# A change to a kernel

A Trainium2 kernel in raw Bass. Each change is traced through the code before it is run; then its result is given, and at the end why.

## The inputs

From the reference program:

~~~python
D_MODEL = 1024
BATCH = 1
SEQ = 256
DEPTH = 1
EPS = 1e-6
CHUNK = 128
SSD_INNER = D_MODEL
SSD_HEADDIM = 64
SSD_HEADS = SSD_INNER // SSD_HEADDIM
SSD_GROUPS = 2
SSD_STATE = 128
SSD_CONV = 4
SSD_CONV_DIM = SSD_INNER + 2 * SSD_GROUPS * SSD_STATE
LRU_WIDTH = D_MODEL
LRU_BLOCKS = 4
LRU_BLOCK = LRU_WIDTH // LRU_BLOCKS
LRU_CONV = 4
LRU_C = 8.0
RET_HEADS = 4
RET_QK_DIM = D_MODEL // (2 * RET_HEADS)
RET_V_DIM = D_MODEL // RET_HEADS
RET_WIDTH = RET_HEADS * RET_V_DIM
ROPE_BASE = 10000.0
FFN_DIM = 3 * D_MODEL
FFN_CONV = 3
N_BRANCHES = 3
IN_SPLITS = (SSD_INNER, SSD_CONV_DIM, SSD_HEADS, LRU_WIDTH, LRU_WIDTH,
             RET_HEADS * RET_QK_DIM, RET_HEADS * RET_QK_DIM, RET_WIDTH, RET_WIDTH,
             N_BRANCHES * D_MODEL)
IN_PROJ_DIM = sum(IN_SPLITS)
DEPTH_2 = 2
CTX_LEN = 256
GRID_W = 64
CONV_W = D_MODEL // 4
CONV_K = 31
MLSTM_DH = 64
MLSTM_W = D_MODEL // 4
MLSTM_HEADS = MLSTM_W // MLSTM_DH
MLSTM_CHUNK = 64
DIFF_DH = 64
Q_BLOCK = 128
def setup_inputs(seed=0):
    out = dict(first_inputs(seed))
    for name, value in second_inputs(seed + 1).items():
        if name != "x":
            out[name + "_2"] = value
    return out
def setup_inputs(seed=0):
    import zlib
    import numpy as np
    out = dict(_drawn_inputs(seed))
    spreads = {}
    factors = {'ssd_conv_b': 3.247,
     'ssd_norm': 4.365,
     'lru_b_a': 8.0,
     'lru_b_i': 8.0,
     'norm_ffn': 3.254,
     'ffn_conv_b': 4.229,
     'norm1_g_2': 5.349,
     'norm2_g_2': 4.538,
     'conv_b_2': 7.593,
     'conv_ln_g_2': 8.0,
     'conv_ln_b_2': 8.0,
     'mlstm_norm_g_2': 8.0,
     'diff_norm_g_2': 7.104,
     'final_g_2': 2.966}
    for name, (base, spread) in spreads.items():
        noise = np.random.default_rng([zlib.crc32(name.encode()), seed]).standard_normal(out[name].shape)
        drawn = base * np.exp(spread * noise) if base else spread * noise
        out[name] = jnp.asarray(drawn.astype(out[name].dtype))
    for name, factor in factors.items():
        out[name] = (out[name] * factor).astype(out[name].dtype)
    return out
~~~

## The kernel

This version passes the check below. Parts that the changes do not touch are left out, as marked.

~~~python
import math
from contextlib import ExitStack
import numpy as np
import concourse.bass as bass
from concourse import mybir
F32 = mybir.dt.float32
F32R = mybir.dt.float32r
U32 = mybir.dt.uint32
ALU = mybir.AluOpType
ACT = mybir.ActivationFunctionType
AX = mybir.AxisListType
P = 128
D = 1024
KT = D // P
# ... lines 15 to 22 left out
RET_H = 4
LRU_O = 8
ML_H, ML_D = 4, 64
DF_H = 4
CONV_K = 31
PEER_H, TOPK, NK = 8, 16, 128
LAYERS = 2
# ... lines 30 to 46 left out
SMALL, N_SMALL = small_columns()
# ... lines 48 to 60 left out
def shape_tables():
# ... lines 62 to 97 left out
    gamma = np.log(1.0 - np.exp2(-5.0 - np.arange(RET_H)))
# ... lines 99 to 126 left out
def build(nc, x, smalls, consts, mix_tables, tables, axial, w_in1, w_lru, w_br, w_o1, w_f1, w_f2, ada, w_in2,
          w_out2, w_q2, keys2, peer_u, peer_v, out):
    ctx = ExitStack()
    with ctx:
        def sb(name, shape):
            return ctx.enter_context(nc.sbuf_tensor(name, shape, F32))
# ... lines 133 to 138 left out
        H, H_r = pair_of("H", [P, KT, 2, T])
# ... lines 140 to 144 left out
        MODS = sb("MODS", [P, LAYERS, 48, 2])
        cond = H[:, 2, 0, :].rearrange("p (a b) -> p a b", b=32)
        arena_at = (nc.sbuf_base + 31) // 32 * 32
        arena = sb("arena", [P, n_arena])
        bank = [ctx.enter_context(nc.psum_tensor(f"bank{i}", [P, 512], F32)) for i in range(8)]
        w_ready = [ctx.enter_context(nc.semaphore(f"w_ready{i}")) for i in range(NS)]
        blocks_done = ctx.enter_context(nc.semaphore("blocks_done"))
# ... lines 152 to 154 left out
        def sm(name):
            o, n = SMALL[name]
            return SM[:, o:o + n]
        def mx(name):
            o, n = MIX[name]
            return MT[:, o:o + n]
        ident = cc("ident")
# ... lines 162 to 176 stand in the diff
                order += [(peer_u[l], i) for i in range(NK)]
                order += [(peer_v[l], i) for i in range(NK)]
        issued = [0]
        used = [0]
        def stream(sp, count):
            end = min(used[0] + count + NS, len(order))
            n = issued[0]
            while n < end:
                w, i = order[n]
                run = 1
                while n + run < end and order[n + run][0] is w and order[n + run][1] == i + run:
                    run += 1
                if n >= NS and run >= 4 * NS:
                    times = run // NS
                    with sp.Fori(0, times) as it:
                        for u in range(NS):
                            sp.wait_ge(blocks_done, it * NS + (n + u - NS + 1))
                            sp.dma_start(ring[:, (n + u) % NS, :], w[it * NS + (i + u)]).then_inc(w_ready[(n + u) % NS], 16)
                    n += times * NS
                else:
                    if n >= NS:
                        sp.wait_ge(blocks_done, n - NS + 1)
                    sp.dma_start(ring[:, n % NS, :], w[i]).then_inc(w_ready[n % NS], 16)
                    n += 1
            issued[0] = n
        def arrived(pe, n, it=None):
            value = 16 * (n // NS + 1)
            pe.wait_ge(w_ready[n % NS], value if it is None else it * 16 + value)
        def col(n, kt, width=P):
            return ring[:, n % NS, kt * width:(kt + 1) * width]
        def product(pe, n, out_ap, rhs, it=None):
# ... lines 208 to 210 left out
            mm.then_inc(blocks_done, 1)
        def high(act, n0, m, a_hi):
            arrived(act, n0 + m)
            if m >= NH:
                act.wait_ge(blocks_done, n0 + m - NH + 1)
            act.activation(ring_hi[:, m % NH, :], ring[:, (n0 + m) % NS, :], ACT.Copy).then_inc(a_hi, 1)
# ... lines 217 to 221 left out
        def product3(pe, n0, m, lows, o, x_hi, x_lo):
# ... lines 223 to 229 left out
            mm.then_inc(blocks_done, 1)
        def turn(pe, k, rows_, o, kept, turned):
            pe.wait_ge(kept, k + 1)
            for j in range(4):
                mm = pe.matmul(o[:, 8 * k + 2 * j:8 * k + 2 * j + 2], rows_[:, k % 2, j * P:(j + 1) * P], cc("gather"),
                               start=True, stop=True)
            mm.then_inc(turned, 1)
        def modulate(pe, n, k, acc, rows_, o, kept, turned):
            if k >= len(acc):
                pe.wait_ge(kept, k - len(acc) + 1)
            for g in range(4):
                arrived(pe, n + g)
                for e in range(2):
                    q = 2 * (g % 2) + e
                    mm = pe.matmul(acc[k % len(acc)][32 * q:32 * q + 32, :], cond[:, 2 * g + e, :],
                                   ring[:, (n + g) % NS, e * 512:(e + 1) * 512], start=(g < 2), stop=(g >= 2))
                mm.then_inc(blocks_done, 1)
            if k:
                turn(pe, k - 1, rows_, o, kept, turned)
        def keep_row(eng, n, k, acc, rows_, kept, turned):
            eng.wait_ge(blocks_done, n + 4)
            if k >= 2:
                eng.wait_ge(turned, k - 1)
            dst, src = rows_[:, k % 2, :], acc[k % len(acc)][:, :]
            copy = eng.activation(dst, src, ACT.Copy) if eng is nc.scalar else eng.tensor_copy(dst, src)
            copy.then_inc(kept, 1)
        def keep_modulation(dve, l, o, first, count):
            dve.tensor_tensor(MODS[:, l, first:first + count, :], o[:, 0:2 * count].rearrange("p (a b) -> p a b", b=2),
                              sm(f"ada_b{l}")[:, first:first + count].unsqueeze(2).to_broadcast([P, count, 2]), ALU.add)
# ... lines 259 to 274 left out
        def rms_phase(jobs, parts=None):
            with Phase("squares", "sums", "inverse", "roots", "v_chain", "normed", "shifted", "highs") as (
                    block, squares, sums, inverse, roots, v_chain, normed, shifted, highs):
# ... lines 278 to 281 left out
                def _(sp):
                    stream(sp, 0)
                @block.scalar
                def _(act):
# ... lines 286 to 290 left out
                    for j in range(len(jobs)):
                        act.wait_ge(inverse, j + 1)
                        act.activation(rs[:, j % 2, :], rs[:, j % 2, :], ACT.Sqrt).then_inc(roots, 1)
                        if parts is not None:
                            for kt in range(KT):
                                act.wait_ge(normed if jobs[j][3] is None else shifted, KT * j + kt + 1)
                                act.activation(parts(j, kt)[0], jobs[j][1](kt), ACT.Copy).then_inc(highs, 1)
# ... lines 298 to 306 left out
                def _(dve):
                    link = linker(dve, v_chain)
# ... lines 309 to 342 left out
        def column(name, first=0):
# ... lines 344 to 375 left out
        n0 = used[0]
        with Phase("tables_in", "by_act", "by_dve", "a_chain", "v_chain", "dt_soft", "a_hi", "p_lo") as (
# ... lines 378 to 395 left out
            def _(dve):
                link = linker(dve, v_chain)
                link(dve.memset(one_row, 1.0))
                dve.wait_ge(blocks_done, n0 + 1)
                dve.tensor_scalar(dtT, bank[0][0:SSD_H, 0:T], sm("dt_bias")[0:SSD_H], None, ALU.add).then_inc(by_dve, 1)
                for b in range(1, 21):
                    _, dst, i = kinds[b]
                    w, bias, nb = (("ssd_conv_w", "ssd_conv_b", 12) if dst is xbc else ("lru_conv_w", "lru_conv_b", 8))
                    y, ps = dst[:, i, :], bank[b % 4]
                    dve.wait_ge(blocks_done, n0 + b + 1)
# ... lines 406 to 418 left out
            def _(act):
# ... lines 420 to 426 left out
                act.activation(acsT, acsT, ACT.Ln, bias=1.0).then_inc(dt_soft, 1)
                for b in range(85):
# ... lines 429 to 433 left out
                    if evac[b] == "act":
                        act.wait_ge(blocks_done, n0 + b + 1)
# ... lines 436 to 446 left out
        ada_rows = H[:, 0:2, :, :].rearrange("p k s t -> p k (s t)")
        n0 = used[0]
        with Phase("v_pad", "a_cond", "small_t", "xs_t", "cb_ps", "bc_ps", "y_ps", "yt_ps", "v_small", "v_xs", "v_cb", "v_seg",
# ... lines 450 to 456 left out
            def _(pe):
# ... lines 458 to 479 left out
                for h in range(SSD_H):
                    if h + 1 < SSD_H:
                        broadcast(h + 1)
                    if h == 0:
                        pe.wait_ge(v_cb, 2)
                        pe.wait_ge(a_cond, 1)
# ... lines 486 to 506 left out
            def _(act):
                act.wait_ge(v_pad, 1)
                act.activation(cond[:, :, 0:2], sm("cond").rearrange("p (a b) -> p a b", b=2), ACT.Silu).then_inc(a_cond, 1)
                for h in range(SSD_H):
                    if 2 <= h < 14:
                        keep_row(act, n0 + 4 * (h - 2), h - 2, [bank[5]], ada_rows, kept, turned)
# ... lines 513 to 515 left out
                for t in range(TT):
                    for c in range(2):
                        act.activation(y_tok[:, t, c * 512:(c + 1) * 512], bank[2 * t + c][:, :],
                                       ACT.Copy).then_inc(a_ytok, 1)
            @block.vector
            def _(dve):
                link = linker(dve, v_chain)
                dve.memset(cond, 0.0).then_inc(v_pad, 1)
# ... lines 524 to 528 left out
                for t in range(TT):
                    dve.wait_ge(xs_t, t + 1)
                    for c in range(2):
                        dve.tensor_tensor(
                            xs_tok[:, t, c * 512:(c + 1) * 512].rearrange("p (h e) -> p h e", e=SSD_P),
                            bank[2 * t + c][:, :].rearrange("p (h e) -> p h e", e=SSD_P),
                            dt_tok[:, t, c * 8:(c + 1) * 8].unsqueeze(2).to_broadcast([P, 8, SSD_P]),
# ... lines 536 to 554 left out
                for b in range(8):
                    dve.wait_ge(yt_ps, b + 1)
                    dve.scalar_tensor_tensor(xbc[:, b, :], xbc[:, b, :], sm("ssd_d")[:, b:b + 1],
                                             bank[4 + 3 * (b % 2)][:, 0:T], ALU.mult, ALU.add).then_inc(v_y, 1)
                dve.wait_ge(turned, 12)
                keep_modulation(dve, 0, bank[6], 0, 48)
                dve.wait_ge(v_y, 8)
                dve.tensor_tensor(xbc[:, 0:8, :], xbc[:, 0:8, :], z_gate, ALU.mult)
        used[0] += 48
        y_ssd = xbc
        A.at = mixer_mark
        rms_phase([(lambda kt: xbc[:, kt, :], lambda kt: xbc[:, kt, :], column("ssd_norm"), None)])
        A.at = mixer_mark
        r_g = A.take(8, T)
        i_g = A.take(8, T)
# ... lines 570 to 587 stand in the diff
                    if o >= 4:
                        pe.wait_ge(a_gates, 2 * (o - 3))
                    for w in range(2):
                        for k in range(2):
                            c = ((o % 4) * 2 + k) * P
                            mm = pe.matmul(bank[o % 4][:, w * T:(w + 1) * T], ring[:, (first + w) % NS, c:c + P],
                                           xl_conv[:, o // 2 * 2 + k, :], start=(k == 0), stop=(k == 1))
                        if o % 4 == 3:
# ... lines 596 to 605 stand in the diff
                lam = sm("lru_lambda")
                link(act.activation(sp_l[:, 0, :], lam, ACT.Abs))
                link(act.activation(sp_l[:, 0, :], sp_l[:, 0, :], ACT.Exp, scale=-1.0))
# ... lines 609 to 615 stand in the diff
                                   bias=sm("lru_b_a")[:, o:o + 1]).then_inc(a_gates, 1)
                    act.activation(i_g[:, o, :], bank[o % 4][:, T:2 * T], ACT.Sigmoid,
                                   bias=sm("lru_b_i")[:, o:o + 1]).then_inc(a_gates, 1)
# ... lines 619 to 625 left out
                for o in range(LRU_O):
                    act.wait_ge(v_u2, o + 1)
                    act.activation(u_t[:, o, :], u_t[:, o, :], ACT.Sqrt).then_inc(a_sqrt, 1)
            @block.vector
            def _(dve):
                link = linker(dve, v_chain)
                dve.wait_ge(a_sp, 1)
                link(dve.tensor_scalar(sp_l[:, 1, :], sm("lru_lambda"), -1.0, 0.0, ALU.mult, ALU.max))
# ... lines 634 to 663 stand in the diff
        tmp = A.take(2, T)
        sc = A.take(2, 384)
# ... lines 666 to 682 stand in the diff
                    if n >= 2:
                        pe.wait_ge(v_rot, n - 1)
                    pe.matmul(bank[n % 2][:, 0:T], mx("rot"), q, start=True, stop=True).then_inc(rot_ps, 1)
                for b in range(8):
                    if b >= 2:
                        pe.wait_ge(a_vt, b - 1)
                    for t in range(TT):
                        mm = pe.transpose(bank[2 + b % 2][:, t * P:(t + 1) * P], v_ret[:, b, t * P:(t + 1) * P], ident)
# ... lines 691 to 701 left out
                for h in range(RET_H):
                    if h + 1 < RET_H:
# ... lines 704 to 707 left out
                    for e in range(2):
                        v = slice((2 * h + e) * P, (2 * h + e + 1) * P)
                        o = bank[h % 2][:, e * T:(e + 1) * T]
# ... lines 711 to 719 stand in the diff
                        pe.wait_ge(v_inv, h - 1)
                    for e in range(2):
                        mm = pe.matmul(bank[4 + h % 2][:, 0:T], ones[:, :], ysq[:, h % 2, e, :], start=(e == 0),
                                       stop=(e == 1))
                    mm.then_inc(norm_ps, 1)
            @block.scalar
            def _(act):
                for b in range(8):
                    act.wait_ge(vt_ps, b + 1)
                    act.activation(v_tok[:, :, b * P:(b + 1) * P],
                                   bank[2 + b % 2][:, 0:T].rearrange("p (t c) -> p t c", t=TT), ACT.Copy).then_inc(a_vt, 1)
                for h in range(RET_H):
                    act.wait_ge(y_ps, h + 1)
                    act.activation(y_ret[:, 2 * h:2 * h + 2, :],
                                   bank[h % 2][:, :].rearrange("p (t c) -> p t c", t=2), ACT.Copy).then_inc(a_y, 1)
                    if h >= 2:
                        act.wait_ge(norm_ps, h - 1)
                    act.wait_ge(a_y, h + 1)
                    act.activation(ysq[:, h % 2, :, :], y_ret[:, 2 * h:2 * h + 2, :], ACT.Square).then_inc(a_sq, 1)
                for h in range(RET_H):
                    act.wait_ge(v_inv, h + 1)
                    act.activation(rs_r[:, h, :], rs_r[:, h, :], ACT.Sqrt).then_inc(a_root, 1)
            @block.vector
            def _(dve):
                link = linker(dve, v_chain)
                for n, (q, name) in enumerate(qk):
                    dve.wait_ge(rot_ps, n + 1)
                    dve.tensor_tensor(tmp[:, n % 2, :], bank[n % 2][:, 0:T], table(name + "_sin"), ALU.mult).then_inc(v_rot, 1)
# ... lines 748 to 765 stand in the diff
                    dve.reciprocal(rs_r[:, h, :], rs_r[:, h, :]).then_inc(v_inv, 1)
                for h in range(RET_H):
                    dve.wait_ge(a_root, h + 1)
# ... lines 769 to 777 stand in the diff
            tm = A.take(T)
            branches = [y_ret, y_lru, y_ssd]
            @block.sync
            def _(sp):
                stream(sp, 24)
# ... lines 783 to 788 left out
            def _(dve):
                link = linker(dve, v_chain)
                for b in range(24):
                    br, d = 2 - b // 8, b % 8
                    dve.wait_ge(blocks_done, n0 + b + 1)
# ... lines 794 to 800 left out
        used[0] += 24
        def residual(n, rhs, gain=None, streams=(1,), kgroups=1):
            n0 = used[0]
            both = len(streams) == 2
            width = 512 if both else T
            with Phase("by_dve") as (block, by_dve):
                @block.sync
                def _(sp):
                    stream(sp, n * kgroups)
                @block.tensor
                def _(pe):
                    for d in range(n):
                        if d >= 4:
                            pe.wait_ge(by_dve, (d - 3) * len(streams))
                        for g in range(kgroups):
# ... lines 816 to 820 left out
                            mm.then_inc(blocks_done, 1)
                @block.vector
                def _(dve):
                    for d in range(n):
                        dve.wait_ge(blocks_done, n0 + (d + 1) * kgroups)
                        for j, s in enumerate(streams):
                            ps = bank[d % 4][:, j * T:(j + 1) * T]
                            if gain is None:
# ... lines 829 to 832 left out
            used[0] += n * kgroups
# ... lines 834 to 837 left out
        n0 = used[0]
        with Phase("v_conv", "a_gelu", "by_dve", "v_chain", "a_hi", "p_lo") as (
                block, v_conv, a_gelu, by_dve, v_chain, a_hi, p_lo):
# ... lines 841 to 865 left out
            def _(dve):
                link = linker(dve, v_chain)
                def up(i):
                    dve.wait_ge(a_gelu, i + 1)
                    dve.wait_ge(blocks_done, n0 + 2 * i + 2)
                    dve.tensor_tensor(f[:, i, :], f[:, i, :], bank[(2 * i + 1) % 6][:, 0:T], ALU.mult).then_inc(by_dve, 1)
                for i in range(FFN_T):
                    y, ps = f[:, i, :], bank[2 * i % 6]
                    w = sm("ffn_conv_w")
                    dve.wait_ge(blocks_done, n0 + 2 * i + 1)
# ... lines 876 to 888 left out
        for l in range(LAYERS):
            last = l == LAYERS - 1
# ... lines 891 to 947 left out
            with Phase("by_act", "by_dve", "padded", "tables_in", "v_tap", "a_hi", "p_lo") as (
# ... lines 949 to 968 left out
                def _(act):
                    for m in range(NH):
                        high(act, n0, m, a_hi)
                    for b, (f, dst, i) in enumerate(kinds):
                        if evac[b] == "act":
                            act.wait_ge(blocks_done, n0 + b + 1)
                            act.activation(dst[:, i, first_of(b):], bank[b % 6][:, first_of(b):], f,
                                           scale=ML_D ** -0.5 if dst is mk else 1.0).then_inc(by_act, 1)
# ... lines 977 to 979 left out
                def _(dve):
                    gb = sm(f"gate_b{l}")
                    dve.wait_ge(blocks_done, n0 + 1)
# ... lines 983 to 985 left out
                    for i in range(2):
                        dve.wait_ge(by_act, i + 1)
                        dve.wait_ge(blocks_done, n0 + 4 + i)
# ... lines 989 to 993 left out
                    for k in range(CONV_K):
                        for i in range(2):
# ... lines 996 to 998 left out
                            if k == 0:
                                dve.tensor_scalar(y, src, tap, sm(f"conv_b{l}")[:, i:i + 1], ALU.mult, ALU.add).then_inc(v_tap, 1)
# ... lines 1001 to 1007 left out
            with Phase("mean_ps", "v_cent", "a_csq", "var_ps", "v_inv", "a_root", "v_norm", "v_chain") as (
# ... lines 1009 to 1013 left out
                def _(dve):
# ... lines 1015 to 1021 left out
                    dve.reciprocal(crs[:, t0:], crs[:, t0:]).then_inc(v_inv, 1)
                    dve.wait_ge(a_root, 1)
# ... lines 1024 to 1036 left out
                def _(act):
# ... lines 1038 to 1040 left out
                    act.wait_ge(v_inv, 1)
                    act.activation(crs[:, t0:], crs[:, t0:], ACT.Sqrt).then_inc(a_root, 1)
# ... lines 1043 to 1071 left out
            with Phase("zeroed", "a_soft", "v_lf", "v_state", "a_en", "tok_ps", "v_tok", "vt_ps", "v_vt", "bc_ps",
# ... lines 1073 to 1086 left out
                def _(act):
# ... lines 1088 to 1090 left out
                    act.activation(Lt, Lt, ACT.Ln, bias=1.0).then_inc(a_soft, 1)
# ... lines 1092 to 1103 left out
                    act.activation(ms, ms, ACT.Sqrt).then_inc(a_root, 1)
# ... lines 1105 to 1148 left out
                def _(dve):
# ... lines 1150 to 1173 left out
                    for h in range(ML_H):
# ... lines 1175 to 1198 left out
                        for d in range(2):
# ... lines 1200 to 1207 left out
                            rb = rec[:, d, a:4].unsqueeze(2).to_broadcast([P, nt, ML_D])
# ... lines 1209 to 1226 left out
                    dve.wait_ge(a_root, 1)
                    dve.tensor_tensor(hv, hv, mv_.unsqueeze(2).to_broadcast([P, 4 * nt, ML_D]), ALU.mult).then_inc(v_hn, 1)
                    for b in range(2):
                        dve.wait_ge(ht_ps, b + 1)
                        dve.scalar_tensor_tensor(mix[:, 2 + b, t0:], bank[b][:, t0:], sm(f"ml_norm{l}"), mo[:, b, t0:],
                                                 ALU.mult, ALU.mult)
            A.at = conv_mark
            dv_tok = A.take(4, 4 * P)
            tmp = A.take(2, T)
            E = A.take(2, 2, 2 * T)
            pT = A.take(2, 2 * T)
            stats = A.take(2, 8)
            yd = A.take(DF_H, 2 * T)
            drs = A.take(2, 2 * T)
# ... lines 1241 to 1256 stand in the diff
                        if n >= 2:
                            pe.wait_ge(v_rot, n - 1)
                        pe.matmul(bank[n % 2][:, 0:T], mx("rot"), q, start=True, stop=True).then_inc(rot_ps, 1)
                    for b in range(4):
                        if b >= 2:
                            pe.wait_ge(a_vt, b - 1)
                        for tt in range(4):
                            mm = pe.transpose(bank[2 + b % 2][:, tt * P:(tt + 1) * P], dv[:, b, tt * P:(tt + 1) * P], ident)
                        mm.then_inc(vt_ps, 1)
                    pe.wait_ge(v_p_rot, 8)
                    pe.wait_ge(a_vt, 4)
                    def scores(n):
                        h, qt = items[n]
                        if n >= 2:
                            pe.wait_ge(a_exp, 2 * (n - 1))
                        nk = keys_of(qt)
                        for s in range(2):
                            r = slice(64 * s, 64 * s + 64)
                            mm = pe.matmul(bank[2 * (n % 2) + s][:, 0:nk], dq[r, h, qt * P:(qt + 1) * P], dk[r, h, 0:nk],
                                           start=True, stop=True)
                        mm.then_inc(sc_ps, 1)
                    scores(0)
                    for n, (h, qt) in enumerate(items):
                        if n + 1 < len(items):
                            scores(n + 1)
                        nk = keys_of(qt)
                        pe.wait_ge(v_p, n + 1)
                        if n >= 2:
                            pe.wait_ge(a_pt, n - 1)
                        for k in range(nk // P):
                            mm = pe.transpose(bank[4 + n % 2][:, k * P:(k + 1) * P], E[:, n % 2, 0, k * P:(k + 1) * P], ident)
                        mm.then_inc(pt_ps, 1)
                        pe.wait_ge(a_pt, n + 1)
# ... lines 1290 to 1298 stand in the diff
                            pe.wait_ge(v_inv, h - 1)
                        pe.matmul(bank[h % 2][:, t0:], ones[:, :], E[:, h % 2, 1, t0:], start=True,
                                  stop=True).then_inc(norm_ps, 1)
                @block.scalar
                def _(act):
                    for b in range(4):
                        act.wait_ge(vt_ps, b + 1)
                        act.activation(dv_tok[:, :, b * P:(b + 1) * P],
                                       bank[2 + b % 2][:, :].rearrange("p (t c) -> p t c", t=4), ACT.Copy).then_inc(a_vt, 1)
                    def softmax(n):
                        nk = keys_of(items[n][1])
                        act.wait_ge(v_max, n + 1)
                        for s in range(2):
# ... lines 1312 to 1321 stand in the diff
                    act.wait_ge(v_o, len(items))
                    for h in range(DF_H):
                        if h >= 2:
                            act.wait_ge(norm_ps, h - 1)
                        act.activation(E[:, h % 2, 1, t0:], yd[:, h, t0:], ACT.Square).then_inc(a_sq, 1)
                    for h in range(DF_H):
                        act.wait_ge(v_inv, h + 1)
                        act.activation(drs[:, h % 2, t0:], drs[:, h % 2, t0:], ACT.Sqrt).then_inc(a_root, 1)
# ... lines 1330 to 1335 stand in the diff
                        dve.tensor_tensor(tmp[:, n % 2, :], bank[n % 2][:, 0:T], ax_t[:, 1, :], ALU.mult).then_inc(v_rot, 1)
                        link(dve.tensor_tensor(q, q, ax_t[:, 0, :], ALU.mult))
                        dve.wait_ge(v_rot, n + 1)
                        dve.tensor_tensor(q, q, tmp[:, n % 2, :], ALU.add).then_inc(v_p_rot, 1)
                    dve.tensor_scalar(dg, sm(f"df_norm{l}"), 1.0 - lam_init, None, ALU.mult)
                    def maxima(n):
                        nk = keys_of(items[n][1])
                        st = stats[:, n % 2, :]
                        dve.wait_ge(sc_ps, n + 1)
                        for s in range(2):
                            w = dve.tensor_reduce(st[:, 4 + s:5 + s], bank[2 * (n % 2) + s][:, 0:nk], AX.X, ALU.max)
                        link(w)
                        dve.tensor_scalar(st[:, 0:2], st[:, 4:6], -0.125, None, ALU.mult).then_inc(v_max, 1)
# ... lines 1349 to 1355 stand in the diff
                        st = stats[:, n % 2, :]
                        dve.wait_ge(a_exp, 2 * (n + 1))
                        link(dve.reciprocal(st[:, 6:8], st[:, 2:4]))
                        dve.tensor_tensor(st[:, 7:8], st[:, 7:8], nlam, ALU.mult).then_inc(v_chain2, 1)
                        link(dve.tensor_scalar(E[:, n % 2, 0, 0:nk], E[:, n % 2, 0, 0:nk], st[:, 6:7], None, ALU.mult))
                        dve.wait_ge(v_chain2, n + 1)
                        dve.scalar_tensor_tensor(E[:, n % 2, 0, 0:nk], E[:, n % 2, 1, 0:nk], st[:, 7:8],
                                                 E[:, n % 2, 0, 0:nk], ALU.mult, ALU.add).then_inc(v_p, 1)
                        if n + 1 < len(items):
                            maxima(n + 1)
# ... lines 1366 to 1371 stand in the diff
                        dve.reciprocal(drs[:, h % 2, t0:], drs[:, h % 2, t0:]).then_inc(v_inv, 1)
# ... lines 1373 to 1378 stand in the diff
            rms_phase(norm_jobs(gain2, 24, streams))
            R = [A.take(3, T) for _ in streams]
            peer_mark = A.at
# ... lines 1382 to 1386 left out
            n0 = used[0]
            with Phase("by_act", "keys_in") as (block, by_act, keys_in):
                @block.sync
                def _(sp):
                    sp.dma_start(KK.rearrange("p a b -> p (a b)"), keys2[l]).then_inc(keys_in, 16)
                    stream(sp, 8)
                    sp.wait_ge(keys_in, 16)
                @block.tensor
                def _(pe):
                    for b in range(8):
                        if b >= 4:
                            pe.wait_ge(by_act, b - 3)
                        product(pe, n0 + b, bank[b % 4][:, t0:],
                                lambda kt: H[:, kt, t0 // T:, :].rearrange("p s t -> p (s t)"))
                @block.scalar
                def _(act):
                    for b in range(8):
                        act.wait_ge(blocks_done, n0 + b + 1)
                        act.activation(qT[:, b, t0:], bank[b % 4][:, t0:], ACT.Copy).then_inc(by_act, 1)
            used[0] += 8
# ... lines 1407 to 1422 left out
            for j, s in enumerate(streams):
                routing = route if j == 0 else []
                n0 = used[0]
                x_hi_, x_lo_ = H_r[:, :, 1 - s, :], H_r[:, :, s, :]
                with Phase("spilled", "x_hi", "x_lo", "s_ps", "a_s", "v_read", "v_diff", "a_e", "v_found", "t_ps", "a_t",
                           "v_chain", "a_hi", "p_lo", "a_gelu") as (
                        block, spilled, x_hi, x_lo, s_ps, a_s, v_read, v_diff, a_e, v_found, t_ps, a_t, v_chain, a_hi, p_lo,
# ... lines 1430 to 1432 left out
                    def _(sp):
                        if routing and not last:
                            sp.dma_start(spill, H[:, :, 1, :]).then_inc(spilled, 16)
                        stream(sp, NK)
                        if routing and not last:
                            sp.wait_ge(spilled, 16)
                    @block.gpsimd
                    def _(pool):
# ... lines 1441 to 1444 left out
                        def low(m, it=None):
                            pool.wait_ge(a_hi, m + 1 if it is None else it * 12 + (m + 1))
# ... lines 1447 to 1455 left out
                    def _(pe):
# ... lines 1457 to 1470 left out
                        def up(c, it=None, first=False):
                            pe.wait_ge(p_lo, c + 1 if it is None else it * 12 + (c + 1))
                            if not first:
                                pe.wait_ge(a_gelu, c - 3 if it is None else it * 12 + (c - 3))
# ... lines 1475 to 1480 left out
                            mm.then_inc(blocks_done, 1)
# ... lines 1482 to 1503 left out
                    def _(act):
                        if routing and not last:
                            act.wait_ge(spilled, 16)
                        for kt in range(KT):
                            act.activation(x_hi_[:, kt, :], H[:, kt, s, :], ACT.Copy).then_inc(x_hi, 1)
                        def high(m, it=None):
                            arrived(act, n0 + m, None if it is None else it * 3)
                            if m >= NH:
                                act.wait_ge(blocks_done, (n0 + m - NH + 1) if it is None else it * 12 + (n0 + m - NH + 1))
                            act.activation(ring_hi[:, m % NH, :], ring[:, (n0 + m) % NS, :], ACT.Copy).then_inc(a_hi, 1)
                        def gelu(c, it=None):
                            act.wait_ge(blocks_done, (n0 + c + 1) if it is None else it * 12 + (n0 + c + 1))
                            row = S[:, c, :] if it is None else S[:, bass.ds(it * 12 + c, 1), :].rearrange("p a t -> p (a t)")
                            act.activation(row, bank[4 + c % 4][:, 0:T], ACT.Gelu).then_inc(a_gelu, 1)
                        for n, tt in enumerate(routing):
                            for b in range(4):
                                act.wait_ge(s_ps, 2 * n + b % 2 + 1)
                                act.activation(SC[n][:, 8 * (b % 2) + b // 2:8 * (b % 2) + 8:2, :],
                                               bank[b][:, :].rearrange("p (h n) -> p h n", h=4), ACT.Copy).then_inc(a_s, 1)
# ... lines 1523 to 1531 left out
                        def keep_found(n):
# ... lines 1533 to 1535 left out
                            act.activation(dst[:, :, (tt % 2) * P:(tt % 2 + 1) * P],
                                           bank[0][:, 0:384].rearrange("p (a b) -> p a b", a=3), ACT.Copy).then_inc(a_t, 1)
# ... lines 1538 to 1625 left out
                with Phase("v_neg", "v_hot", "a_gap", "a_hot", "p_hot", "g_ps", "v_g") as (
                        block, v_neg, v_hot, a_gap, a_hot, p_hot, g_ps, v_g):
                    groups = T // 4
# ... lines 1629 to 1641 left out
                    def _(act):
                        act.wait_ge(v_neg, 2)
                        def hot_rows(g, q, it=0):
                            if g >= 4:
                                act.wait_ge(g_ps, it * 4 + (g - 3))
                            for u in (2, 3):
                                act.activation(gap[:, 2 * q + u - 2, :], cc("iota"), ACT.Abs,
                                               bias=neg[:, 0, bass.ds(it * 16 + (4 * g + u), 1)]).then_inc(a_gap, 1)
                            act.wait_ge(a_gap, it * 8 + (2 * g + 2))
                            for u in (2, 3):
                                t = it * 16 + (4 * g + u)
                                act.activation(hotA[:, 4 * q + u, :], gap[:, 2 * q + u - 2, :], ACT.Relu,
                                               bias=wts[:, bass.ds(t, 1)], scale=neg[:, 1, bass.ds(t, 1)]).then_inc(a_hot, 1)
# ... lines 1655 to 1705 left out
                with Phase("back", "a_hi", "v_lo", "v_whi", "v_w") as (block, back, a_hi, v_lo, v_whi, v_w):
                    @block.sync
                    def _(sp):
                        if s == 0:
                            sp.dma_start(H[:, :, 1, :], spill).then_inc(back, 16)
# ... lines 1711 to 1714 left out
                    def _(act):
                        def high(m, it=None):
                            arrived(act, n0 + m, None if it is None else it * 3)
                            if m >= NH or it is not None:
                                act.wait_ge(blocks_done, (n0 + m - NH + 1) if it is None else it * 12 + (n0 + m - NH + 1))
                            act.activation(ring_hi[:, m % NH, :], ring[:, (n0 + m) % NS, :], ACT.Copy).then_inc(a_hi, 1)
# ... lines 1721 to 1728 left out
                    def _(dve):
                        def low(m, it=None):
                            dve.wait_ge(a_hi, m + 1 if it is None else it * 12 + (m + 1))
# ... lines 1732 to 1734 left out
                        def split(c, it=None, first=False):
                            if not first:
                                dve.wait_ge(blocks_done, (n0 + c - 1) if it is None else it * 12 + (n0 + c - 1))
                            w = S[:, c, :] if it is None else S[:, bass.ds(it * 12 + c, 1), :].rearrange("p a t -> p (a t)")
                            dve.tensor_copy(W_hi[:, c % 2, :], w).then_inc(v_whi, 1)
                            dve.wait_ge(v_whi, c + 1 if it is None else it * 12 + (c + 1))
# ... lines 1741 to 1753 left out
                    def _(pe):
                        def down(c, it=None, start=False, stop=False):
                            pe.wait_ge(v_lo, c + 1 if it is None else it * 12 + (c + 1))
                            pe.wait_ge(v_w, c + 1 if it is None else it * 12 + (c + 1))
# ... lines 1758 to 1767 left out
                            mm.then_inc(blocks_done, 1)
# ... lines 1769 to 1777 left out
                with Phase("a_y", "t_ps", "v_x") as (block, a_y, t_ps, v_x):
# ... lines 1779 to 1782 left out
                    def _(act):
                        for c in range(2):
                            for t in range(TT):
                                act.activation(y_tok[:, t, c * 512:(c + 1) * 512], bank[2 * t + c][:, :],
                                               ACT.Copy).then_inc(a_y, 1)
# ... lines 1788 to 1804 left out
        with Phase("stored") as (block, stored):
            @block.sync
            def _(sp):
                sp.dma_start(out, H[:, :, 1, :]).then_inc(stored, 16)
# ... lines 1809 to 1819 left out
def lay_out(i):
    z = np.zeros
    sm = z((P, N_SMALL), np.float32)
# ... lines 1823 to 1859 left out
    for l in range(LAYERS):
# ... lines 1861 to 1880 left out
        order = [w[:, 256:512], w[:, 0:256], w[:, 1280:1536], w[:, 512:1280], w[:, 1552:3088]]
# ... lines 1882 to 1905 left out
~~~

## The check

Each version is built for the chip and then run in the instruction-level simulator with its race detector on. The run must end, and the outputs must be finite and agree with the reference within bounds. A version can fail by a data race, a semaphore race, a deadlock, NaN or inf, wrong values, a read of memory that it has not written, or a refusal by the build. The simulator fills memory that was never written with NaN and refuses most reads of bytes that still belong to an earlier tile.

## Change 1, to the kernel above

~~~diff
--- before.py
+++ after.py
@@ -162,15 +162,15 @@
         order = []
         order += [(w_in1, i) for i in range(85)]
         order += [(ada[0], i) for i in range(48)]
-        order += [(w_lru, i) for i in (0, 1)] + [(ada[1], i) for i in range(12)]
-        order += [(w_lru, i) for i in (2, 3)] + [(ada[1], i) for i in range(12, 24)]
-        order += [(ada[1], i) for i in range(24, 48)]
+        order += [(w_lru, i) for i in range(4)]
         order += [(w_br, i) for i in range(24)]
         order += [(w_o1, i) for i in range(8)]
         order += [(w_f1, i) for i in range(48)]
         order += [(w_f2, i) for i in range(24)]
         for l in range(LAYERS):
             order += [(w_in2[l], i) for i in range(25)]
+            if l == 0:
+                order += [(ada[1], i) for i in range(48)]
             order += [(w_out2[l], i) for i in range(8)]
             order += [(w_q2[l], i) for i in range(8)]
             for _ in range(2 if l == 0 else 1):
@@ -570,18 +570,17 @@
         sp_l = A.take(3, 8)
         n0 = used[0]
         with Phase("v_c", "a_lam", "v_r", "a_r", "a_sp", "v_sp", "gates_ps", "a_gates", "a_exp", "v_u2",
-                   "a_sqrt", "v_u", "v_scan", "a_chain", "v_chain", "kept", "turned") as (
+                   "a_sqrt", "v_u", "v_scan", "a_chain", "v_chain") as (
                 block, v_c, a_lam, v_r, a_r, a_sp, v_sp, gates_ps, a_gates, a_exp, v_u2, a_sqrt, v_u, v_scan,
-                a_chain, v_chain, kept, turned):
+                a_chain, v_chain):
             u_t = A.take(8, T)
-            ada_rows = H[:, 0:2, :, :].rearrange("p k s t -> p k (s t)")
             @block.sync
             def _(sp):
-                stream(sp, 28)
+                stream(sp, 4)
             @block.tensor
             def _(pe):
                 for o in range(LRU_O):
-                    first = n0 + o // 4 * 14
+                    first = n0 + o // 4 * 2
                     if o % 4 == 0:
                         arrived(pe, first)
                         arrived(pe, first + 1)
@@ -596,10 +595,6 @@
                             mm.then_inc(blocks_done, 1)
                     if o % 4 != 3:
                         mm.then_inc(gates_ps, 1)
-                    else:
-                        for k in range(3):
-                            modulate(pe, first + 2 + 4 * k, o // 4 * 3 + k, [bank[5], bank[7]], ada_rows, bank[6], kept, turned)
-                turn(pe, 5, ada_rows, bank[6], kept, turned)
             @block.scalar
             def _(act):
                 link = linker(act, a_chain)
@@ -609,7 +604,7 @@
                 act.activation(sp_l[:, 0, :], sp_l[:, 0, :], ACT.Ln, bias=1.0).then_inc(a_sp, 1)
                 for o in range(LRU_O):
                     if o % 4 == 3:
-                        act.wait_ge(blocks_done, n0 + o // 4 * 14 + 2)
+                        act.wait_ge(blocks_done, n0 + o // 4 * 2 + 2)
                     else:
                         act.wait_ge(gates_ps, o + 1 - o // 4)
                     act.activation(r_g[:, o, :], bank[o % 4][:, 0:T], ACT.Sigmoid,
@@ -634,30 +629,21 @@
                 link(dve.tensor_tensor(sp_l[:, 0, :], sp_l[:, 1, :], sp_l[:, 0, :], ALU.add))
                 dve.tensor_scalar(sp_l[:, 1, :], sp_l[:, 0, :], 8.0, None, ALU.mult)
                 dve.tensor_scalar(sp_l[:, 2, :], sp_l[:, 0, :], -8.0, None, ALU.mult).then_inc(v_sp, 1)
-                def keep(k):
-                    keep_row(dve, n0 + k // 3 * 14 + 2 + k % 3 * 4, k, [bank[5], bank[7]], ada_rows, kept, turned)
-                for k in range(3):
-                    keep(k)
                 dve.wait_ge(a_gates, 16)
                 link(dve.tensor_tensor(i_g, i_g, xl_conv, ALU.mult))
-                keep(3)
                 for o in range(LRU_O):
                     dve.wait_ge(a_exp, o + 1)
                     a, u, xo = r_g[:, o, :], u_t[:, o, :], xl_conv[:, o, :]
                     link(dve.tensor_tensor(xo, a, a, ALU.mult))
                     link(dve.scalar_tensor_tensor(u, xo, 1.0, u, ALU.add, ALU.mult))
                     dve.tensor_scalar(u, u, 1e-34, None, ALU.max).then_inc(v_u2, 1)
-                keep(4)
                 for o in range(LRU_O):
                     dve.wait_ge(a_sqrt, o + 1)
                     a, u = r_g[:, o, :], u_t[:, o, :]
                     link(dve.tensor_tensor(u, u, i_g[:, o, :], ALU.mult))
                     link(dve.tensor_tensor_scan(u, a, u, 0.0, ALU.mult, ALU.add))
                     dve.tensor_tensor(xl_conv[:, o, :], u, y_gate[:, o, :], ALU.mult)
-                keep(5)
-                dve.wait_ge(turned, 6)
-                keep_modulation(dve, 1, bank[6], 0, 24)
-        used[0] += 28
+        used[0] += 4
         y_lru = xl_conv
         A.at = mixer_mark
         v_tok = A.take(TT, D)
@@ -666,17 +652,15 @@
         y_ret = A.take(8, T)
         ysq = A.take(2, 2, T)
         rs_r = A.take(RET_H, T)
-        ada_rows = H[:, 0:2, :, :].rearrange("p k s t -> p k (s t)")
         n0 = used[0]
         with Phase("rot_ps", "v_rot", "rotated", "vt_ps", "a_vt", "sc_ps", "v_sc", "y_ps", "a_y", "a_sq", "norm_ps",
-                   "v_inv", "a_root", "v_chain", "kept", "turned") as (
+                   "v_inv", "a_root", "v_chain") as (
                 block, rot_ps, v_rot, rotated, vt_ps, a_vt, sc_ps, v_sc, y_ps, a_y, a_sq, norm_ps, v_inv, a_root,
-                v_chain, kept, turned):
-            taken = [2, 2, 1, 1]
+                v_chain):
             qk = [(q_ret[:, h, :], "ret") for h in range(RET_H)] + [(k_ret[:, h, :], "retk") for h in range(RET_H)]
             @block.sync
             def _(sp):
-                stream(sp, 24)
+                stream(sp, 0)
             @block.tensor
             def _(pe):
                 for n, (q, _) in enumerate(qk):
@@ -711,9 +695,6 @@
                         pe.matmul(o, v_tok[:, 0, v], sc[:, h % 2, 0:T], start=True, stop=False)
                         mm = pe.matmul(o[:, P:T], v_tok[:, 1, v], sc[:, h % 2, T:384], start=False, stop=True)
                     mm.then_inc(y_ps, 1)
-                    for k in range(sum(taken[:h]), sum(taken[:h + 1])):
-                        modulate(pe, n0 + 4 * k, k, [bank[2], bank[3]], ada_rows, bank[7], kept, turned)
-                turn(pe, 5, ada_rows, bank[7], kept, turned)
                 for h in range(RET_H):
                     pe.wait_ge(a_sq, h + 1)
                     if h >= 2:
@@ -748,18 +729,12 @@
                     link(dve.tensor_tensor(q, q, table(name + "_cos"), ALU.mult))
                     dve.wait_ge(v_rot, n + 1)
                     dve.tensor_tensor(q, q, tmp[:, n % 2, :], ALU.add).then_inc(rotated, 1)
-                def keep(h):
-                    for k in range(sum(taken[:h]), sum(taken[:h + 1])):
-                        keep_row(dve, n0 + 4 * k, k, [bank[2], bank[3]], ada_rows, kept, turned)
                 for h in range(RET_H):
                     dve.wait_ge(sc_ps, h + 1)
                     if h >= 2:
                         dve.wait_ge(y_ps, h - 1)
                     dve.tensor_tensor(sc[:, h % 2, :], bank[4 + h % 2][:, 0:384],
                                       table("ret_mask")[:, h * 384:(h + 1) * 384], ALU.mult).then_inc(v_sc, 1)
-                    if h:
-                        keep(h - 1)
-                keep(RET_H - 1)
                 for h in range(RET_H):
                     dve.wait_ge(norm_ps, h + 1)
                     link(dve.tensor_scalar(rs_r[:, h, :], bank[4 + h % 2][:, 0:T], 1.0 / T, EPS, ALU.mult, ALU.add))
@@ -769,9 +744,6 @@
                     y = y_ret[:, 2 * h:2 * h + 2, :]
                     link(dve.tensor_tensor(y, y, rs_r[:, h, :].unsqueeze(1).to_broadcast([P, 2, T]), ALU.mult))
                     dve.tensor_tensor(y, y, g_gate[:, 2 * h:2 * h + 2, :], ALU.mult)
-                dve.wait_ge(turned, 6)
-                keep_modulation(dve, 1, bank[7], 24, 24)
-        used[0] += 24
         merged = z_gate
         n0 = used[0]
         with Phase("by_dve", "v_chain") as (block, by_dve, v_chain):
@@ -1241,16 +1213,21 @@
             dg = A.take(1)
             items = [(h, qt) for h in range(DF_H) for qt in (range(2, 4) if last else range(4))]
             with Phase("rot_ps", "v_rot", "rotated", "vt_ps", "a_vt", "sc_ps", "v_max", "a_exp", "v_p", "pt_ps",
-                       "a_pt", "o_ps", "v_o", "a_sq", "norm_ps", "v_inv", "a_root", "v_chain", "v_p_rot", "v_chain2") as (
+                       "a_pt", "o_ps", "v_o", "a_sq", "norm_ps", "v_inv", "a_root", "v_chain", "v_p_rot", "v_chain2", "v_pad", "a_cond", "kept", "turned") as (
                     block, rot_ps, v_rot, rotated, vt_ps, a_vt, sc_ps, v_max, a_exp, v_p, pt_ps, a_pt, o_ps, v_o,
-                    a_sq, norm_ps, v_inv, a_root, v_chain, v_p_rot, v_chain2):
+                    a_sq, norm_ps, v_inv, a_root, v_chain, v_p_rot, v_chain2, v_pad, a_cond, kept, turned):
                 ax_t = A.take(2, T)
+                ada_rows = H[:, 0:2, :, :].rearrange("p k s t -> p k (s t)")
+                groups = [] if last else list(range(12))
+                n0 = used[0]
+                o_of = [bank[6][:, i * P:(i + 1) * P] for i in range(2)]
+                turned_to = bank[6][:, 256:512]
                 qk = [dq[:, h, T:] for h in range(DF_H)] + [dk[:, h, T:] for h in range(DF_H)]
                 keys_of = lambda qt: T if qt < 2 else 2 * T
                 @block.sync
                 def _(sp):
                     sp.dma_start(ax_t.rearrange("p a b -> p (a b)"), axial).then_inc(rotated, 16)
-                    stream(sp, 0)
+                    stream(sp, 4 * len(groups))
                 @block.tensor
                 def _(pe):
                     for n, q in enumerate(qk):
@@ -1290,9 +1267,15 @@
                         if n >= 2:
                             pe.wait_ge(v_o, n - 1)
                         for k in range(nk // P):
-                            mm = pe.matmul(bank[6 + n % 2][:, 0:P], dv_tok[:, k, h * P:(h + 1) * P],
+                            mm = pe.matmul(o_of[n % 2], dv_tok[:, k, h * P:(h + 1) * P],
                                            pT[:, n % 2, k * P:(k + 1) * P], start=(k == 0), stop=(k == nk // P - 1))
                         mm.then_inc(o_ps, 1)
+                        if n in groups:
+                            if n == 0:
+                                pe.wait_ge(a_cond, 1)
+                            modulate(pe, n0 + 4 * n, n, [bank[7]], ada_rows, turned_to, kept, turned)
+                        elif n - 1 in groups:
+                            turn(pe, n - 1, ada_rows, turned_to, kept, turned)
                     for h in range(DF_H):
                         pe.wait_ge(a_sq, h + 1)
                         if h >= 2:
@@ -1312,10 +1295,16 @@
                             act.activation(E[:, n % 2, s, 0:nk], bank[2 * (n % 2) + s][:, 0:nk], ACT.Exp,
                                            bias=stats[:, n % 2, s:s + 1], scale=0.125,
                                            accum_out=stats[:, n % 2, 2 + s:3 + s]).then_inc(a_exp, 1)
+                    if groups:
+                        act.wait_ge(v_pad, 1)
+                        act.activation(cond[:, :, 0:2], sm("cond").rearrange("p (a b) -> p a b", b=2),
+                                       ACT.Silu).then_inc(a_cond, 1)
                     softmax(0)
                     for n, (h, qt) in enumerate(items):
                         if n + 1 < len(items):
                             softmax(n + 1)
+                        if n - 1 in groups:
+                            keep_row(act, n0 + 4 * (n - 1), n - 1, [bank[7]], ada_rows, kept, turned)
                         nk = keys_of(qt)
                         act.wait_ge(pt_ps, n + 1)
                         act.activation(pT[:, n % 2, 0:nk], bank[4 + n % 2][:, 0:nk], ACT.Copy).then_inc(a_pt, 1)
@@ -1330,6 +1319,8 @@
                 @block.vector
                 def _(dve):
                     link = linker(dve, v_chain)
+                    if groups:
+                        dve.memset(cond, 0.0).then_inc(v_pad, 1)
                     dve.wait_ge(rotated, 16)
                     for n, q in enumerate(qk):
                         dve.wait_ge(rot_ps, n + 1)
@@ -1349,7 +1340,7 @@
                     def keep(n):
                         h, qt = items[n]
                         dve.wait_ge(o_ps, n + 1)
-                        dve.tensor_copy(yd[:, h, qt * P:(qt + 1) * P], bank[6 + n % 2][:, 0:P]).then_inc(v_o, 1)
+                        dve.tensor_copy(yd[:, h, qt * P:(qt + 1) * P], o_of[n % 2]).then_inc(v_o, 1)
                     maxima(0)
                     for n, (h, qt) in enumerate(items):
                         nk = keys_of(qt)
@@ -1366,6 +1357,9 @@
                         if n:
                             keep(n - 1)
                     keep(len(items) - 1)
+                    if groups:
+                        dve.wait_ge(turned, 12)
+                        keep_modulation(dve, 1, turned_to, 0, 48)
                     for h in range(DF_H):
                         dve.wait_ge(norm_ps, h + 1)
                         link(dve.tensor_scalar(drs[:, h % 2, t0:], bank[h % 2][:, t0:], 1.0 / P, EPS, ALU.mult, ALU.add))
@@ -1373,6 +1367,7 @@
                         dve.wait_ge(a_root, h + 1)
                         dve.scalar_tensor_tensor(mix[:, 4 + h, t0:], yd[:, h, t0:], dg, drs[:, h % 2, t0:],
                                                  ALU.mult, ALU.mult)
+            used[0] += 4 * len(groups)
             A.at = mix_mark
             residual(8, lambda kt: mix[:, kt, t0:], gain=lambda d, s: mod[:, 16 + d, s:s + 1], streams=streams)
             A.at = layer_mark
~~~

### Trace

1. Hunks in order.
- `order`: w_lru becomes a run of 4, and ada[1] (48 blocks) moves after w_in2[0].
- LRU phase: `kept, turned`, `ada_rows`, all `modulate`/`keep` calls and the final turn leave. The stride goes from 14 to 2 and the stream from 28 to 4.
- Retention phase: its modulation (banks 2, 3, 7) leaves and `stream(sp, 0)` replaces 24.
- Diff-attention phase: semaphores `v_pad, a_cond, kept, turned` are added, with `ada_rows` and `cond` in H and `groups` of 12 in layer 0. `o_of` is bank 6 columns 0:128 and 128:256, `turned_to` is bank 6 columns 256:512, and the row accumulator is bank 7. `keep` reads `o_of`, `keep_modulation` writes MODS[:, 1], and `used` grows by 48.

2. Do the order and the stream counts agree? The LRU phase uses blocks n0..n0+3: o=0..3 take `first = n0`, o=4..7 take n0+2. Two increments come at o=3 and two at o=7, four in all, and `used[0] += 4`. ACT waits n0+2 at o=3 and n0+4 at o=7, which match. Retention consumes none and streams none. The w_br phase follows at the next index, as `order` has it. In the diff phase of layer 0, 12 modulate calls of 4 blocks make 48. Layer 1 has `groups = []`, count 0, and `order` adds ada[1] only for l == 0. The counts agree.

3. Is the ring fed without a hang? `it * 3` beside `it * 12` puts NS at 4. When the phase starts, ada blocks 0..3 are already issued. `end` is used+52, so 44 ada blocks remain: 11 trips of 4 if the tensor identity test holds, otherwise single issues. Trip 0 waits blocks_done n0+1..n0+4. The last w_out2 prefetch, n0+51, waits n0+48, which the 48 increments reach. All phases up to the diff phase stream zero after w_in2, so the slots stay put.

4. Do removed producers leave a wait behind? In LRU the waits on `kept` and `turned` go with their increments, and gates_ps still counts o=0,1,2 and 4,5,6 against `o + 1 - o // 4`. Retention's remaining waits (y_ps, sc_ps, v_inv) keep their producers. Nothing is orphaned.

5. Who writes `cond` before PE reads it? DVE runs `memset(cond, 0.0)` and increments v_pad. ACT waits v_pad 1, writes Silu into columns 0:2 and increments a_cond. PE waits `a_cond, 1` at n=0 ahead of modulate. ada_rows is H[:, 0:2] and cond is H[:, 2, 0], so they are disjoint. After the w_in2 products, the printed code shows no read of H before the next rms_phase; some phases between are left out. The operands are the same kind as in the SSD phase.

6. Can PE and ACT wait on each other through kept/turned? n=0: PE finishes o_ps 1, then modulate(0) raises blocks_done to n0+4 with no turn. ACT trip 1 does keep_row(0), waiting n0+4, then its pT copy. PE at n=1 waits a_pt 2, then modulate(1) waits kept 1 (done), and turn(0) raises turned to 1. At n=6, ACT keep_row(5) waits blocks_done n0+24 and turned 4; modulate(5) has brought turned to 5. At n=12, keep_row(11) waits n0+48, then PE runs turn(11) by the `elif`, waiting kept 12, and turned becomes 12. DVE waits turned 12 after its loop, and no DVE work that PE needs for this lies behind that wait. No cycle.

7. Does start=True in the shared bank 6 destroy a partial sum? The PSUM section of the Trainium skill says such a matmul clears the written-bits of the whole bank over its quadrants, not the data. The o matmuls of one item run k=0..nk/P-1 back to back on PE, and the turns are complete single matmuls between items. No group is open across another, so values survive.

8. Is bank 7 safe? modulate(k) for k>=1 waits kept k, so the ACT read of row k-1 is finished. ACT reads only after blocks_done n0+4k+4. Its quadrants each receive start for g<2 and stop for g>=2, by disjoint partitions. Ordered.

9. Is bank 6 ordered between PE and DVE? Previously o used `bank[6 + n % 2]`, so PE wrote one bank while DVE read the other. Now both parities fall in bank 6. PE's wait before o(n) is `pe.wait_ge(v_o, n - 1)`, which covers keep(n-2) only. Take n=5: o(5) writes bank 6 columns 128:256 after v_o 4, which is keep(3). DVE trip 5 emits v_p 6, then maxima(6), then keep(4), reading bank 6 columns 0:128 and raising v_o to 5. PE needs v_p 6 and a_pt 6 for o(5), and neither follows keep(4). maxima(6) waits for sc_ps 7, which PE issued before waiting v_p 6, so it does not delay PE. Hence `dve.tensor_copy(yd..., o_of[0])` and the PE matmul into `o_of[1]` touch the same bank and all four quadrants with no order. The columns are disjoint, but the PSUM section says a collision is per bank and quadrant, whatever the address.

10. Does another wait close it? a_pt(6) comes from ACT after pt_ps 6 and keep_row(4), and neither depends on keep(4). At n=1 there is no v_o wait at all, and keep(0) may overlap o(1). The turns add more: turn(n-1) writes bank 6 columns 256 and up after o_ps n+1, while keep(n) in DVE trip n+1 waits only that o_ps. Nothing closes it. Layer 1 has the same o_of pairing.

11. Is MODS[:, 1] complete before use? keep_modulation(1, turned_to, 0, 48) reads 96 columns, all filled by 12 turns of 8, before layer 1. Any transform of MODS in left-out lines is not visible. The AP slices of `turned_to` are legal.

12. Weighing. Counts, waits, cond and accumulation hold. The fault found is bank 6, read by DVE and written by PE with no order from item 1 onward. No value would be wrong by bytes alone, so the outcome hangs on bank granularity in the race check. The forecast is a PSUM bank conflict reported in the diff-attention phase of layer 0.

Verdict before the run: it fails with a data race (chance of passing: 24 in 100).

### Result

The version failed with a data race.

~~~text
PsumBankConflict: PSUM bank conflict (core 0): PE WRITE(bank6) and the earlier DVE READ(bank6) both use PSUM bank 6, partitions 0-31, and nothing orders them: the earlier instruction is DVE instruction #798 and engine PE is only synchronized with DVE instructions through #797.
Prior Instruction I-10048 : DVE TensorCopy wait:S[o_ps]>=1 out=[dt.float32@arena_set+29488:[[36100, 128], [1, 128]]] in=[dt.float32@bank6_set:[[512, 128], [1, 128]]]  update:S[v_o]++1
Current Instruction I-9424 :  PE Matmult wait:S[a_pt]>=2 out=[dt.float32@bank6_set+128:[[512, 128], [1, 128]]] in=[dt.float32@arena_set+28960:[[36100, 128], [1, 128]], dt.float32@arena_set+23840:[[36100, 128], [1, 128]]] start_tensor_calc=True stop_tensor_calc=False tile_size=(128, 128) tile_position=(0, 0) 
~~~

## Trying a fix

Steps 9 and 10 found it: DVE #798, waiting `o_ps` 1, is `keep(0)` reading bank 6, and the PE matmul at `bank6_set+128` is o(1). One repair is `v_o` n before item n's bank 6 writes, and `turn(n - 1)` issued before `o_ps` n+1 releases `keep(n)`.

~~~diff
--- before.py
+++ after.py
@@ -1265,10 +1265,6 @@
                         mm.then_inc(pt_ps, 1)
                         pe.wait_ge(a_pt, n + 1)
-                        if n >= 2:
-                            pe.wait_ge(v_o, n - 1)
-                        for k in range(nk // P):
-                            mm = pe.matmul(o_of[n % 2], dv_tok[:, k, h * P:(h + 1) * P],
-                                           pT[:, n % 2, k * P:(k + 1) * P], start=(k == 0), stop=(k == nk // P - 1))
-                        mm.then_inc(o_ps, 1)
+                        if n >= 1:
+                            pe.wait_ge(v_o, n)
                         if n in groups:
                             if n == 0:
@@ -1277,4 +1273,8 @@
                         elif n - 1 in groups:
                             turn(pe, n - 1, ada_rows, turned_to, kept, turned)
+                        for k in range(nk // P):
+                            mm = pe.matmul(o_of[n % 2], dv_tok[:, k, h * P:(h + 1) * P],
+                                           pT[:, n % 2, k * P:(k + 1) * P], start=(k == 0), stop=(k == nk // P - 1))
+                        mm.then_inc(o_ps, 1)
                     for h in range(DF_H):
                         pe.wait_ge(a_sq, h + 1)
~~~

Every bank 6 write of item n now follows `keep(n - 1)` and precedes `keep(n)`. The tighter wait closes no cycle: `keep(n - 1)` needs `o_ps` n and, through `maxima(n + 1)`, `sc_ps` n+2, both issued earlier by PE. ACT runs `keep_row(n - 1)` before `a_pt` n+1, so `turn(n - 1)` is fed. What remains is a use of H or MODS in left-out lines that the first fault hid. Chance of passing: 85 in 100.

The patched version passed the check.

The run bears out the cure: `pe.wait_ge(v_o, n)` closes both bank 6 pairs. The patched version was not run on a chip. The cause's "`turn(n - 1)` issued before `o_ps` n+1" is not needed: `maxima(n + 2)` waits `sc_ps` n+3 before `keep(n)`. The move adds order, holding o(n) behind `modulate`. PE gives up overlapping o(n) with `keep(n - 1)`. Changing the wait alone should do; it was not run.

## Why change 1 failed

The PSUM page judges a collision by bank and quadrant, so disjoint columns do not help. The earlier `bank[6 + n % 2]` protected these lines: neighbouring items had different banks, and `v_o` n-1 covers the previous use of the same one.

On a chip. The failing version could go wrong there: the PSUM page reports `PSUM_COLLISION` and mostly wrong read data when the two overlap. Not run there.

The trace in hindsight. The forecast was right; steps 9 and 10 decided it, and "At n=1 there is no v_o wait at all" names the reported pair.

Step 9, "so it does not delay PE", is false: o(5) waits `a_pt` 6, and ACT issues `softmax(6)` first, which needs `v_max` 7 from `maxima(6)`. Step 10's account of `a_pt(6)` omits that link.

Step 10 also says "keep(n) in DVE trip n+1 waits only that o_ps". For the items with turns, `maxima(n+2)` before it waits `sc_ps` n+3, issued after turn(n-1), so that pair was already ordered. The unordered second pair is turn(n-1) against `keep(n-1)`, which no run reported; the patched version orders it by `v_o` n.

Steps 3, 5 and 11 lean partly on left-out lines.

To carry over. When two alternating PSUM outputs are packed into one bank to free another, recheck each wait by bank and quadrant: a wait that covers the use two items back no longer suffices when the neighbouring item's read is in the same bank and a shared quadrant, unless another chain of waits orders that read against the write.
